# A change to a kernel

A Trainium2 kernel in Tile. Each change is traced through the code before it is run; then its result is given, and at the end why.

## The inputs

From the reference program:

~~~python
D_MODEL = 1024
BATCH = 1
SEQ = 512
DEPTH = 2
N_MIXERS = 4
D_FF = 2816
NORM_EPS = 1e-6
N_SUBLAYERS = 3
N_ADA = 3 * N_SUBLAYERS
POOL_WINDOWS = (2, 4, 8, 16)
POOL_GROUP = D_MODEL // len(POOL_WINDOWS)
POOL_MAX_W = max(POOL_WINDOWS)
FOX_HEADS = 16
FOX_HEAD_DIM = D_MODEL // FOX_HEADS
FOX_BLOCK = 128
S5_GROUP = 16
S5_GROUPS = D_MODEL // S5_GROUP
S5_STATE = 64
S5_DT_MIN = 1e-3
S5_DT_MAX = 1e-1
CONV_WIDTH = 3
LAYERS_PER_MIXER = tuple(len(range(m, DEPTH, N_MIXERS)) for m in range(N_MIXERS))
HEAD_DIM = 64
A_HEADS = 8
B_HEADS = 4
DILATED_CONFIGS = ((128, 1), (512, 4), (2048, 16))
MAX_WINDOW = 2048
Q_BLOCK = 128
A_WIDTH = A_HEADS * HEAD_DIM
B_QK_WIDTH = B_HEADS * 2 * HEAD_DIM
B_V_WIDTH = B_HEADS * 2 * HEAD_DIM
ATTN_IN = 3 * A_WIDTH + 2 * B_QK_WIDTH + B_V_WIDTH
ATTN_OUT = A_WIDTH + B_V_WIDTH
ATTN_SPLITS = (A_WIDTH, 2 * A_WIDTH, 3 * A_WIDTH, 3 * A_WIDTH + B_QK_WIDTH, 3 * A_WIDTH + 2 * B_QK_WIDTH)
LRU_WIDTH = D_MODEL
LRU_BLOCKS = 8
def setup_inputs(seed=0):
    out = dict(first_inputs(seed))
    for name, value in second_inputs(seed + 1).items():
        if name != "x":
            out[name + "_2"] = value
    return out
def setup_inputs(seed=0):
    import zlib
    import numpy as np
    out = dict(_drawn_inputs(seed))
    spreads = {}
    factors = {'norm_g': 3.893,
     'pool_scale': 3.228,
     'fox_q_gain': 8.0,
     'fox_k_gain': 8.0,
     'attn_norm_2': 3.626,
     'a_q_norm_2': 32.708,
     'a_k_norm_2': 40.372,
     'b_q_norm_2': 7.292,
     'b_k_norm_2': 7.352,
     'b_sub_norm_2': 157.857,
     'b_lam_q1_2': 32.448,
     'b_lam_k1_2': 200.0,
     'rec_norm_2': 20.439,
     'rec_conv_b_2': 13.783,
     'rec_gate_a_b_2': 58.646,
     'rec_gate_x_b_2': 57.278,
     'ffn_norm_2': 18.45,
     'ffn_conv_b_2': 31.924}
    for name, (base, spread) in spreads.items():
        noise = np.random.default_rng([zlib.crc32(name.encode()), seed]).standard_normal(out[name].shape)
        drawn = base * np.exp(spread * noise) if base else spread * noise
        out[name] = __import__('jax').numpy.asarray(drawn.astype(out[name].dtype))
    for name, factor in factors.items():
        out[name] = (out[name] * factor).astype(out[name].dtype)
    return out
~~~

## The kernel

This version passes the check below. Parts that the changes do not touch are left out, as marked.

~~~python
import math
import numpy as np
import concourse.bass as bass
from concourse import mybir
F32 = mybir.dt.float32
F32R = mybir.dt.float32r
BF16 = mybir.dt.bfloat16
I32 = mybir.dt.int32
AF = mybir.ActivationFunctionType
ALU = mybir.AluOpType
AX = mybir.AxisListType
P = 128
S = 512
NT = S // P
D = 1024
KD = D // P
# ... lines 17 to 19 left out
FDIM = 3072
CH = 8
NCHUNK = 501 + 16
FULL = [(0, S)]
HALVES = [(0, 256), (256, 512)]
# ... lines 25 to 35 left out
def f32(ap):
    return ap.bitcast(F32)
class Net:
    def __init__(self, tc, ins, out, pools):
        self.tc, self.nc, self.i, self.out = tc, tc.nc, ins, out
        self.con, self.wp, self.act, self.sm, self.ps, self.dr = pools
        self.order = []
# ... lines 43 to 58 stand in the diff
        return self.ps.tile([P, 512], F32, tag=tag, name=self.name(s))
    def vec(self, name, k=0, n=1):
        o = VOFF[name] + k
        return self.vecs[:, o:o + n]
    def weight(self, *desc):
        nc = self.nc
# ... lines 65 to 80 stand in the diff
        for d in descs:
            self.weight(*d)
        k = (len(self.order) - 1) % CH - 1
        return self.cur[0][:, k * P:(k + 2) * P], self.cur[1][:, k * P:(k + 2) * P]
    def mm3(self, out, w, x, start, stop):
        mm = self.nc.tensor.matmul
        mm(out, w[0], x[0], start=start, stop=False)
        mm(out, w[0], x[1], start=False, stop=False)
        mm(out, w[1], x[0], start=False, stop=stop)
# ... lines 90 to 113 stand in the diff
    def adaln_cols(self, l, s):
        a = self.small(KD, "ada_a")
        self.nc.vector.scalar_tensor_tensor(a, self.modcols(l, s, 1), 1.0, self.vec("norm_g", (l * 3 + s) * KD, KD),
                                            ALU.add, ALU.mult)
        return a, self.modcols(l, s, 0)
    def gate_cols(self, l, s, half):
        c = self.small(KD, "coef")
        nc = self.nc
        if half:
            nc.vector.tensor_scalar(c, self.modcols(l, s, 2), 0.5, 0.5, ALU.mult, ALU.add)
        else:
            nc.vector.tensor_scalar(c, self.modcols(l, s, 2), 1.0, None, ALU.add)
        return c
    def rstd(self, ss, w, n):
        nc = self.nc
        v, y, t = self.small(w, "v"), self.small(w, "y"), self.small(w, "t")
        nc.vector.tensor_scalar(v, ss, 1.0 / n, EPS, ALU.mult, ALU.add)
        nc.vector.tensor_scalar(y.bitcast(I32), v.bitcast(I32), -0.5, 1597463007, ALU.mult, ALU.add)
        for _ in range(3):
            nc.vector.tensor_tensor(t, y, y, ALU.mult)
            nc.vector.scalar_tensor_tensor(t, t, -0.5, v, ALU.mult, ALU.mult)
            nc.vector.scalar_tensor_tensor(y, t, 1.5, y, ALU.add, ALU.mult)
        return y
    def square(self, m, t0, t1, late):
        nc = self.nc
        if m == 0:
            if t0 == 0:
# ... lines 141 to 150 stand in the diff
        inserts = list(inserts)
        for c, fn in units:
            while inserts and t >= inserts[0][0]:
                inserts.pop(0)[1]()
            fn()
            t += c
        for _, fn in inserts:
            fn()
    def stat(self, hf):
        t0, t1 = HALVES[hf]
        nb = (t1 - t0) // P
        with self.tc.high_priority(offset=2 * NPRI):
            st = self.bank("s", "st")
            for b in range(nb):
                self.nc.tensor.matmul(st[:, b:b + 1], self.acc[:, t0 + b * P:t0 + (b + 1) * P], self.ones, start=True, stop=True)
            self.rs[hf] = self.rstd(st[:, :nb], nb, D)
    def spread(self, hf):
        t0, t1 = HALVES[hf]
        rb = self.bank("s", "rb")
        for b in range((t1 - t0) // P):
# ... lines 171 to 200 stand in the diff
        x = self.x[:, m, t0:t1]
        if coef is None:
            nc.vector.tensor_tensor(x, ps[:, t0:t1], x, ALU.add)
        else:
            nc.vector.scalar_tensor_tensor(x, ps[:, t0:t1], coef[:, m:m + 1], x, ALU.mult, ALU.add)
        if final == "norm":
            self.square(m, t0, t1, late)
        elif final == "out":
            nc.sync.dma_start(self.out[m][:, t0:t1], x)
    def project_out(self, xs, desc, coef, final, m0=0, tail=0):
        n = len(xs)
        for m in range(m0, KD - tail):
            ps = self.bank("mm")
            for k in range(n):
                self.mm3(ps, self.weight(*desc(k, m)), xs[k], k == 0, k == n - 1)
            self.residual(m, 0, S, ps, coef, final)
        ws, pss = {}, {}
        def unit(m, hf, k):
            t0, t1 = HALVES[hf]
# ... lines 220 to 226 stand in the diff
                with self.tc.high_priority(offset=2 * NPRI):
                    self.residual(m, t0, t1, ps, coef, final, late=True)
        return [[(0.33, lambda m=m, hf=hf, k=k: unit(m, hf, k)) for m in range(KD - tail, KD) for k in range(n)] for hf in range(2)]
    def project(self, xs, descs):
        pss = [self.bank("mm") for _ in descs]
        n = len(xs)
        for ps, desc in zip(pss, descs):
            for k in range(n):
                self.mm3(ps, self.weight(*desc(k)), xs[k], k == 0, k == n - 1)
        return pss
    def head_units(self, hn, descs, pss, halves=True):
        tags = ["mm", "o", "mm", "mm", "t", "t"]
        ws = {}
        def unit(j, k, hf):
            if k == 0 and hf != 1:
                pss.append(self.bank(tags[j]))
            if hf != 1:
                ws[j, k] = self.weight(*descs[j](k))
            t0, t1 = (0, S) if hf is None else HALVES[hf]
            self.mm3(pss[j][:, t0:t1], ws[j, k], (hn[k][0][:, t0:t1], hn[k][1][:, t0:t1]), k == 0, k == KD - 1)
        nj = range(len(descs))
        if not halves:
# ... lines 249 to 260 stand in the diff
        else:
            a, shift = self.adaln_cols(l, s)
            hn = self.boundary(tail, a, shift,
                               lambda hn: self.head_units(hn, [desc(q) for j in range(2) for q in (j, nj + j)], pss))
        for gi, g in enumerate(groups):
            hid = []
            for j in g:
                pg, pu = pss[2 * j:2 * j + 2] if 2 * j < len(pss) else self.project(hn, [desc(j), desc(nj + j)])
                y = self.slot()
                nc.scalar.activation(y, pg, AF.Silu)
                nc.vector.tensor_tensor(y, pu, y, ALU.mult)
                h, lo = self.slot(F32R), self.slot(F32R)
                self.split(y, h, lo)
                hid.append((h, lo))
            last = gi == len(groups) - 1
            if gi == 0:
                coef = self.gate_cols(l, s, True)
            tail = self.project_out(hid, lambda k, m, j0=g[0]: ("ffn_w_out", (l, f), j0 + k, m), coef,
                                    "norm" if last else None, tail=ntail if last else 0)
        return tail
    def begin(self, head):
        nc = self.nc
        for m in range(KD):
            self.square(m, 0, S, True)
        hn = [(self.slot(F32R, s="hn"), self.slot(F32R, s="ln")) for _ in range(KD)]
        units = head(hn)
        per = len(units) // KD
        a, shift = self.small(KD, "ada_a"), self.modcols(0, 0, 0)
        rbs = []
        for hf in range(2):
            self.stat(hf)
        for hf in range(2):
            rbs.append(self.spread(hf))
        self.pre, self.pool_subs = 0, True
        for k in range(KD):
            for comp in (1, 0):
# ... lines 297 to 303 stand in the diff
    def pool(self, tail):
        nc = self.nc
# ... lines 306 to 353 stand in the diff
        dm = df = 0.0
        k = 0
        for c, fn in main:
            fn()
            dm += c
            while k < len(fill) and df + 0.5 * fill[k][0] <= tf * dm / tm:
                df += fill[k][0]
                fill[k][1]()
                k += 1
        for _, fn in fill[k:]:
            fn()
    def proj_units(self, hn, desc, done):
        pss, ws = [], {}
        mm = self.nc.tensor.matmul
        def unit(k, b):
            if k == 0:
                pss.append(self.bank("mm"))
# ... lines 371 to 382 left out
    def v_units(self, hn, desc, out):
        vs = []
        out.append(lambda j, c, w: vs[j // 2][:, (j % 2) * 256 + c:(j % 2) * 256 + c + w])
        mm = self.nc.tensor.matmul
        def half(b):
            st = {}
            def unit(k):
                if k == 0:
                    st["ps"] = self.bank("mm")
                ps = st["ps"]
                wh, wl = self.weight2(desc(k))
                for i in range(2):
                    o, t = ps[:, i * 256:i * 256 + 256], (2 * b + i) * P
                    xh, xl = hn[k][0][:, t:t + P], hn[k][1][:, t:t + P]
                    mm(o, xh, wh, start=k == 0 and i == 0, stop=False)
                    mm(o, xh, wl, start=False, stop=False)
                    mm(o, xl, wh, start=False, stop=k == KD - 1 and i == 1)
                if k == KD - 1:
                    v = self.slot(s="v")
                    self.nc.scalar.copy(v, ps)
                    vs.append(v)
            return [(0.65, lambda k=k: unit(k)) for k in range(KD)]
        return [half(0), half(1)]
    def qk_units(self, hn, desc, gq, gk, out):
        nc = self.nc
        raws = []
        def done(pss):
            ss = self.small(16, "ss")
            for b, ps in enumerate(pss):
                sq = self.slot(s="sq")
# ... lines 413 to 415 left out
            for b, ps in enumerate(pss):
                raw = self.slot(s="qk")
# ... lines 418 to 420 left out
        def turn(b, g):
            t = self.bank("mm")
            for i in range(NT):
                c = (i % 2) * 256 + b * P
                nc.tensor.transpose(t[:, i * P:(i + 1) * P], raws[i // 2][:, c:c + P], self.ident)
            h, l = self.slot(F32R, s="qkh"), self.slot(F32R, s="qkl")
            nc.scalar.activation(h, t, AF.Identity, scale=g)
            nc.vector.scalar_tensor_tensor(l, t, g, f32(h), ALU.mult, ALU.subtract)
            out.append((h, l))
# ... lines 430 to 461 left out
    def value_units(self, ps, v, o, first, last):
        nc = self.nc
        pts = {}
        def turn(j):
            if j == 0:
                first()
            t = self.bank("t", "pt")
            for i in range(j, NT):
                nc.tensor.transpose(t[:, (i - j) * P:(i - j + 1) * P], ps[i][:, j * P:(j + 1) * P], self.ident)
            pt = self.pack(pts, NT - 1 - j)
            n = (NT - j) * P
            (nc.vector.tensor_copy if j == PTD else nc.scalar.copy)(pt[:, :n], t[:, :n])
# ... lines 474 to 490 left out
    def plain_pair(self, qk, bias2, masked, v, ots):
        nc = self.nc
        st = {}
        heads = []
        for hh in range(2):
# ... lines 496 to 501 left out
            def last(hh=hh):
                if hh == 0:
                    return
                ot = self.slot(s="ot")
                nc.vector.tensor_tensor(ot.rearrange("p (g e)->p g e", e=64), st["o"].rearrange("p (g e)->p g e", e=64),
                                        st["rc"].unsqueeze(2).broadcast_to([P, 8, 64]), ALU.mult)
                ots.append(ot)
            heads.append((self.score_units(qk, hh, lambda i, hh=hh: bias2()[hh](i), masked, ps, nrs),
                          self.value_units(ps, lambda j, hh=hh: v(j, hh),
                                           lambda i, hh=hh: st["o"].rearrange("p (i h e)->p i h e", i=NT, h=2)[:, i, hh, :],
                                           first, last)))
        return heads
    def diff_head(self, qk, bias, v, nlam, lam_init, ots):
        nc = self.nc
        p0, p1, n0, n1 = {}, {}, [], []
        st = {}
        def first():
            mix, rc = self.small(4, "mix"), self.small(4, "rc")
            nc.vector.reciprocal(mix, n1[1])
            nc.vector.scalar_tensor_tensor(mix, n0[1], nlam, mix, ALU.mult, ALU.mult)
            nc.vector.reciprocal(rc, n0[1])
            for i in range(NT):
                n = P * (i + 1)
# ... lines 525 to 536 stand in the diff
                                           ALU.mult, ALU.mult)
            ots.append(ot)
        s0, s1 = self.score_units(qk, 0, lambda i: bias()(i), False, p0, n0), self.score_units(qk, 1, lambda i: bias()(i), False, p1, n1)
        return [(s0 + s1, self.value_units(p0, v, lambda i: st["o"][:, i * P:(i + 1) * P], first, last))]
    def attend(self, tail, gain, shift, make, wo):
        st = {}
        def head(hn):
# ... lines 544 to 550 stand in the diff
        n = len(pairs)
        ots = []
        heads = [p["heads"](ots) for p in pairs]
        tv = []
        outs = []
        turn = lambda i: (0.43, lambda: self.out_units(ots[i], outs)[0][1]())
        for p in range(n):
            fill = []
            if p + 1 < n:
                qp, qt = pairs[p + 1]["qk"]
                fill += [u for kk in zip(*qp) for u in kk]
                if vq:
                    v = vq.pop(0)
                    fill += v[:LATE] + qt + v[LATE:]
                else:
                    units, rest = wo(outs)
                    fill = [turn(0)] + [u for i in range(1, p - 1) for u in fill[4 * i - 4:4 * i] + [turn(i)]]
# ... lines 568 to 585 stand in the diff
        return tail
    def fox(self, tail):
        nc = self.nc
        a, shift = self.adaln_cols(1, 1)
# ... lines 590 to 594 left out
        st = {}
        def gate(hn):
            pf = self.bank("mm")
            for k in range(KD):
                self.mm3(pf, self.weight(W, (0,), k, 24), hn[k], k == 0, k == KD - 1)
            z, e, mn = self.slot(), self.slot(), self.slot()
            nc.scalar.activation(z[:nh], pf[:nh], AF.Identity, bias=self.vec("fox_b_f")[:nh])
            nc.scalar.activation(e[:nh], z[:nh], AF.Abs)
            nc.scalar.activation(e[:nh], e[:nh], AF.Exp, scale=-1.0)
            nc.scalar.activation(e[:nh], e[:nh], AF.Ln, bias=1.0)
            nc.vector.tensor_scalar(mn[:nh], z[:nh], 0.0, None, ALU.min)
            nc.vector.tensor_tensor(e[:nh], e[:nh], mn[:nh], ALU.subtract)
            cum = self.slot(s="cum")
            nc.vector.tensor_tensor_scan(cum[:nh], self.ones[:nh].broadcast_to([nh, S]), e[:nh], 0.0, ALU.mult, ALU.add)
            st["cum"] = self.dr.tile([nh, S], F32, tag="cum", name=self.name("cumd"))
            nc.sync.dma_start(st["cum"], cum[:nh])
# ... lines 611 to 618 stand in the diff
        def make(hn):
            pairs, vout = [], []
            for p in range(8):
                qk = []
# ... lines 623 to 628 left out
                pairs.append(d)
            return pairs, [(5.2, lambda: gate(hn))]
        coef = self.gate_cols(1, 1, False)
        return self.attend(tail, a, shift, make, lambda outs: self.wo_units(outs, ("fox_w_o", (0,)), coef))
    def wo_units(self, outs, w, coef):
# ... lines 634 to 651 stand in the diff
        gs = {}
        for n in "ab":
            g = self.small(1, "gq")
            nc.vector.tensor_scalar(g, self.vec(f"{n}_q_norm_2"), 0.125, None, ALU.mult)
# ... lines 656 to 658 left out
        junk = self.slot()
        for t in range(2):
            nc.vector.tensor_tensor_reduce(junk[:, :64], lv[:, 128 * t:128 * t + 64], lv[:, 128 * t + 64:128 * t + 128],
                                           1.0, 0.0, ALU.mult, ALU.add, ls[:, t:t + 1])
        nc.scalar.activation(ls[:, :2], ls[:, :2], AF.Exp)
        nlam = self.small(1, "nlam")
        lam_init = 0.8 - 0.6 * math.exp(-0.3 * 0)
        nc.vector.tensor_tensor(nlam, ls[:, 1:2], ls[:, 0:1], ALU.subtract)
        nc.vector.tensor_scalar(nlam, nlam, -lam_init, None, ALU.add)
# ... lines 668 to 674 stand in the diff
            vout = []
            for p in range(8):
                qk = []
                d = dict(v=None)
# ... lines 679 to 685 left out
                if b:
                    d["heads"] = lambda ots, p=p, qk=qk, e=e: self.diff_head(
                        qk, lambda: toep(8 + e), lambda j: vout[p // 2](j, (p % 2) * P, P), nlam, lam_init, ots)
                else:
                    d["heads"] = lambda ots, p=p, qk=qk: self.plain_pair(
                        qk, lambda: [toep(2 * p), toep(2 * p + 1)], False, lambda j, hh: vout[p // 2](j, (p % 2) * P + hh * 64, 64), ots)
# ... lines 692 to 699 left out
        nc.scalar.activation(c, ps, AF.Identity, bias=bias, scale=tap(width - 1))
        for s in range(1, width):
            nc.vector.scalar_tensor_tensor(c[:, s:], ps[:, :S - s], tap(width - 1 - s), c[:, s:], ALU.mult, ALU.add)
    def conv_ffn(self, l, tail):
        nc = self.nc
        nj = FDIM // P
        desc = lambda j: lambda k: ("ffn_w_up_2", (l,), k, j)
        groups = [range(0, 12), range(12, nj)]
        ahead = []
        hn = self.boundary(tail, self.vec("ffn_norm_2", l * KD, KD), None,
                           lambda hn: self.head_units(hn, [desc(q) for j in range(2) for q in (j, nj + j)], ahead))
        for gi, g in enumerate(groups):
            hid = []
            for j in g:
                pss = ahead[2 * j:2 * j + 2] if j < 2 else self.project(hn, [desc(j), desc(nj + j)])
                cs = []
# ... lines 716 to 724 left out
            last = gi == len(groups) - 1
            final = None if not last else ("norm" if l == 0 else "out")
            tail = self.project_out(hid, lambda k, m, j0=g[0]: ("ffn_w_down_2", (l,), j0 + k, m), None, final,
                                    tail=2 if final == "norm" else 0)
# ... lines 729 to 734 left out
        nc.scalar.activation(e, e, AF.Exp, scale=-1.0)
# ... lines 736 to 748 left out
    def recurrent(self, tail):
# ... lines 750 to 754 left out
        ahead = []
        hn = self.boundary(tail, self.vec("rec_norm_2", 0, KD), None,
                           lambda hn: self.head_units(hn, [desc(KD + n) for n in range(4)], ahead))
        self.pool_subs = True
        xr, ys, ivs, sig = {}, {}, {}, []
        def conv(n, ps):
            x = self.slot(s="xr")
            self.conv_into(x, ps, "rec_conv_w_2", 0, KD, 4, self.vec("rec_conv_b_2", n), n)
            h, l = self.slot(F32R), self.slot(F32R)
            self.split(x, h, l)
            xr[n] = x, h, l
        def gates(n):
            x, h, l = xr.pop(n)
            pa, px = self.bank("t"), self.bank("t")
            y, iv = self.slot(s="ry"), self.slot(s="iv")
            self.mm3(pa, self.weight("rec_gate_a_w_2", (0, n), 0, 0), (h, l), True, True)
            self.mm3(px, self.weight("rec_gate_x_w_2", (0, n), 0, 0), (h, l), True, True)
            nc.scalar.activation(y, pa, AF.Sigmoid, bias=self.vec("rec_gate_a_b_2", n))
            sig.append(nc.scalar.activation(iv, px, AF.Sigmoid, bias=self.vec("rec_gate_x_b_2", n)))
# ... lines 774 to 806 stand in the diff
            nc.vector.scalar_tensor_tensor(u, a, 1.0, u, ALU.add, ALU.mult)
            nc.vector.tensor_tensor(u, u, ivs[n], ALU.mult)
            nc.vector.tensor_tensor_scan(ivs[n], a, u, 0.0, ALU.mult, ALU.add)
            nc.vector.tensor_tensor(u, ivs[n], pgs[n], ALU.mult)
            h, l = self.slot(F32R), self.slot(F32R)
            self.split(u, h, l)
            outs.append((h, l))
        tail = self.project_out(outs, lambda k, m: ("rec_w_out_2", (0,), k, m), None, "norm", tail=3)
        self.pool_subs = False
        return tail
    def load(self):
        nc, i, con = self.nc, self.i, self.con
        self.cond = [self.slot(s="cond") for _ in range(2)]
        for k, t in enumerate(self.cond):
            nc.sync.dma_start(t, i["c"][:, k * 512:(k + 1) * 512].broadcast_to([P, 512]))
# ... lines 822 to 835 left out
        self.rcnt = con.tile([P, 16], F32, name="rcnt")
        nc.sync.dma_start(self.rcnt, i["rcnt"])
        self.lamv = con.tile([P, 256], F32, name="lamv")
        nc.sync.dma_start(self.lamv, i["lamv"].broadcast_to([P, 256]))
        self.bsub = con.tile([P, P], F32, name="bsub")
        nc.sync.dma_start(self.bsub, i["b_sub_norm"].broadcast_to([P, P]))
        self.mod = con.tile([P, 144], F32, name="mod")
        self.ones = con.tile([P, 1], F32, name="ones")
        nc.vector.memset(self.ones, 1.0)
    def go(self):
        self.load()
# ... lines 847 to 853 stand in the diff
        self.ada_need(1, 0, (0, 1))
        t = self.ffn1(0, 2, t)
        self.ada_flush()
        self.ada_need(1, 0, (2,))
        self.ada_need(1, 1, (0, 1, 2))
        self.ada_need(1, 2, (0, 1, 2))
        t = self.ffn1(1, 0, t)
        self.ada_flush()
        t = self.fox(t)
        t = self.ffn1(1, 2, t)
# ... lines 864 to 868 left out
NPRI = 500
APRI = 0
MMB = 3
TB = 2
# ... lines 873 to 884 stand in the diff
            tc.tile_pool(name="act", bufs=ACTB) as act, \
            tc.tile_pool(name="sm", bufs=10) as sm, \
            tc.tile_pool(name="dr", bufs=1, space=bass.MemoryType.DRAM) as dr, \
            tc.tile_pool(name="pmm", bufs=MMB, space=bass.MemoryType.PSUM) as pmm, \
            tc.tile_pool(name="paux", bufs=2, space=bass.MemoryType.PSUM) as paux, \
            tc.tile_pool(name="pt", bufs=TB, space=bass.MemoryType.PSUM) as pt, \
            tc.tile_pool(name="po", bufs=1, space=bass.MemoryType.PSUM) as po:
        class Banks:
            def tile(self, shape, dt, tag, name):
                return {"mm": pmm, "s": paux, "t": pt, "o": po}[tag].tile(shape, dt, tag=tag, name=name)
        net = Net(tc, ins, out, (con, wp, act, sm, Banks(), dr))
        with tc.manual_schedule(engines={tc.nc.tensor.engine}):
            net.go()
        assert len(net.order) == NCHUNK * CH, len(net.order)
    return net.order
# ... lines 900 to 902 left out
def shape_constants():
# ... lines 904 to 908 left out
    toep = []
# ... lines 910 to 914 left out
    rcnt = np.broadcast_to(1.0 / np.arange(1, 17), (P, 16))
    f = lambda a: np.ascontiguousarray(a, dtype=np.float32)
    return dict(toep=f(np.stack(toep)), tri=f(tri), rcnt=f(rcnt), ident=np.eye(P, dtype=np.float32))
SHAPES = dict(wstream=(NCHUNK, P, CH * P), ada_t=(2, 9 * D, D), xt=(KD, P, S), c=(1, D), vecs=(P, NV),
# ... lines 919 to 943 left out
def kernel(**inputs):
# ... lines 945 to 948 left out
    ins = {k: nc.dram_tensor(f"in_{k}_dram", s, F32, kind="ExternalInput").ap() for k, s in SHAPES.items()}
    out = nc.dram_tensor("out_0_dram", (KD, P, S), F32, kind="ExternalOutput").ap()
    with tile.TileContext(nc) as tc:
        order = build(tc, ins, out)
# ... lines 953 to 956 left out
~~~

## The check

Each version is built for the chip and then run in the instruction-level simulator with its race detector on. The run must end, and the outputs must be finite and agree with the reference within bounds. A version can fail by a data race, a semaphore race, a deadlock, NaN or inf, wrong values, a read of memory that it has not written, or a refusal by the build. The simulator fills memory that was never written with NaN and refuses most reads of bytes that still belong to an earlier tile. Tile gives a tile its slot at its first write; tiles of one tag take their slots in the order in which the code first writes them, while other ready work may be reordered; a deadlock over slots is found when the kernel is built. The race detector takes semaphore waits and drains, with what follows from them, as order. Queue order serves between TensorE's matmuls and transposes, except in the row-tile case below; on another engine it does not order a compute instruction's write after an earlier compute instruction's read, whatever the distance. It also counts as data races, when nothing orders them, two engines on one PSUM bank and 32-partition quadrant, reads included; two matmuls from different row tiles of one tiling mode into one bank and quadrant; and two Pool instructions in which different Q7 cores both read or both write the same 16 partitions, the cores being counted from each operand's start partition. A wait on an engine's compute instruction covers its earlier compute instructions. Most reads of SBUF or PSUM bytes last written under another tensor's name are refused, padding included.

## Change 1, to the kernel above

~~~diff
--- before.py
+++ after.py
@@ -43,16 +43,21 @@
         self.cur = None
         self.ada_q = []
         self.pool_subs = False
+        self.quiet = 0
+        self.ada_wait = []
         self.pre = PRE
         self.rs = {}
         self.n = 0
     def name(self, s):
         self.n += 1
         return f"{s}_{self.n}"
-    def slot(self, dt=F32, w=512, s="a"):
-        return self.act.tile([P, w], dt, tag="act", name=self.name(s))
-    def ahead(self, tag):
-        return self.act.tile([P, S], F32, tag=tag, name=self.name(tag), bufs=FBB)
+    def slot(self, dt=F32, s="a"):
+        return self.act.tile([P, S], dt, tag="act", name=self.name(s))
+    def half(self, s, tag="half"):
+        return self.act.tile([P, 256], F32, tag=tag, name=self.name(s), bufs=HB if tag == "half" else QB)
+    def ahead(self, s):
+        t = self.wp.tile([P, 2 * S], F32, tag="ada", name=self.name(s), bufs=ADAB)
+        return t[:, :S], t[:, S:]
     def small(self, w, s="s"):
         return self.sm.tile([P, w], F32, tag=f"sm{w}", name=self.name(s))
     def bank(self, tag, s="ps"):
@@ -65,16 +70,22 @@
         n = len(self.order)
         c, k = divmod(n, CH)
         if k == 0:
+            quiet = (self.quiet > 0) + (self.quiet > NCHUNK)
             with self.tc.high_priority(offset=self.pre):
                 raw = self.wp.tile([P, CH * P], F32, tag="raw", name=self.name("raw"), bufs=RAWB)
                 h = self.wp.tile([P, CH * P], F32R, tag="wh", name=self.name("wh"), bufs=WB)
                 l = self.wp.tile([P, CH * P], F32R, tag="wl", name=self.name("wl"), bufs=WB)
                 nc.sync.dma_start(raw, self.i["wstream"][c])
                 nc.scalar.activation(h, raw, AF.Copy)
-                (nc.gpsimd if self.pool_subs else nc.vector).tensor_tensor(l, raw, f32(h), ALU.subtract)
+                (nc.gpsimd if self.pool_subs or quiet == 1 else nc.vector).tensor_tensor(l, raw, f32(h), ALU.subtract)
             self.cur = (h, l)
-            if self.ada_q:
-                self.ada_tile(*self.ada_q.pop(0))
+            if quiet:
+                self.quiet -= 1
+            elif self.ada_q or self.ada_wait:
+                if len(self.ada_wait) > 1 or not self.ada_q:
+                    self.ada_dot(*self.ada_wait.pop(0))
+                if self.ada_q:
+                    self.ada_wait.append(self.ada_load(*self.ada_q.pop(0)))
         self.order.append(desc)
         return self.cur[0][:, k * P:(k + 1) * P], self.cur[1][:, k * P:(k + 1) * P]
     def weight2(self, descs):
@@ -90,24 +101,30 @@
     def split(self, y, h, l, hbias=None):
         self.nc.scalar.activation(h, y, AF.Copy)
         self.nc.vector.tensor_tensor(l, y, f32(h), ALU.subtract)
-    def ada_tile(self, l, s, comp, k):
-        nc = self.nc
-        col = (l * 9 + s * 3 + comp) * KD + k
-        raw = self.wp.tile([P, D], F32, tag="raw", name=self.name("raw"), bufs=RAWB)
-        nc.sync.dma_start(raw, self.i["ada_t"][l, ((s * 3 + comp) * KD + k) * P:((s * 3 + comp) * KD + k + 1) * P, :])
+    def ada_load(self, l, s, comp, k):
+        raw = self.wp.tile([P, D], F32, tag="ada", name=self.name("ada"), bufs=ADAB)
+        self.nc.sync.dma_start(raw, self.i["ada_t"][l, ((s * 3 + comp) * KD + k) * P:((s * 3 + comp) * KD + k + 1) * P, :])
+        return raw, (l * 9 + s * 3 + comp) * KD + k
+    def ada_dot(self, raw, col):
+        nc = self.nc
         init = self.vec("ada_b", col)
         for t in range(2):
             r = raw[:, t * 512:(t + 1) * 512]
             with self.tc.high_priority(offset=APRI if self.pre else 0):
                 nc.vector.tensor_tensor_reduce(r, r, self.cond[t], 1.0, init, ALU.mult, ALU.add, self.mod[:, col:col + 1])
             init = self.mod[:, col:col + 1]
+    def ada_tile(self, *q):
+        self.ada_dot(*self.ada_load(*q))
     def ada_need(self, l, s, comps):
         for comp in comps:
             for k in range(KD):
                 self.ada_q.append((l, s, comp, k))
     def ada_flush(self):
-        while self.ada_q:
-            self.ada_tile(*self.ada_q.pop(0))
+        while self.ada_q or self.ada_wait:
+            if self.ada_q:
+                self.ada_wait.append(self.ada_load(*self.ada_q.pop(0)))
+            if len(self.ada_wait) > 1 or not self.ada_q:
+                self.ada_dot(*self.ada_wait.pop(0))
     def modcols(self, l, s, comp):
         o = (l * 9 + s * 3 + comp) * KD
         return self.mod[:, o:o + KD]
@@ -141,10 +158,11 @@
                 self.acc = self.slot(s="acc")
             nc.scalar.activation(self.acc[:, t0:t1], self.x[:, 0, t0:t1], AF.Square)
             return
-        sq = self.slot(s="sq")
-        nc.scalar.activation(sq[:, :t1 - t0], self.x[:, m, t0:t1], AF.Square)
+        sq = self.half("sq", "hsq") if t1 - t0 <= 256 else self.slot(s="sq")
+        a = nc.scalar.activation(sq[:, :t1 - t0], self.x[:, m, t0:t1], AF.Square)
         eng = nc.vector if late else nc.gpsimd
-        eng.tensor_tensor(self.acc[:, t0:t1], self.acc[:, t0:t1], sq[:, :t1 - t0], ALU.add)
+        b = eng.tensor_tensor(self.acc[:, t0:t1], self.acc[:, t0:t1], sq[:, :t1 - t0], ALU.add)
+        self.squared = a, b
     @staticmethod
     def run(units, inserts=()):
         t = 0.0
@@ -171,30 +189,52 @@
             self.nc.tensor.matmul(rb[:, b * P:(b + 1) * P], self.rs[hf][:, b:b + 1].broadcast_to([P, P]), self.ident,
                                   start=True, stop=True)
         return rb
-    def apply(self, k, hf, rb, gain, shift, hn):
-        nc = self.nc
+    def scaled(self, k, hf, rb, gain):
         t0, t1 = HALVES[hf]
-        w = t1 - t0
-        y = self.slot(s="yn")[:, :w]
-        nc.vector.scalar_tensor_tensor(y, self.x[:, k, t0:t1], gain[:, k:k + 1], rb[:, :w], ALU.mult, ALU.mult)
+        y = self.half("yn")
+        return y, self.nc.vector.scalar_tensor_tensor(y, self.x[:, k, t0:t1], gain[:, k:k + 1], rb[:, :t1 - t0], ALU.mult, ALU.mult)
+    def parts(self, k, hf, y, shift, hn):
+        nc = self.nc
+        t0, t1 = HALVES[hf]
         h, l = hn[k][0][:, t0:t1], hn[k][1][:, t0:t1]
         if shift is None:
             self.split(y, h, l)
         else:
             nc.scalar.activation(h, y, AF.Identity, bias=shift[:, k:k + 1])
             nc.vector.scalar_tensor_tensor(l, y, shift[:, k:k + 1], f32(h), ALU.add, ALU.subtract)
-    def norm_half(self, hf, gain, shift, hn):
+    def norm_half(self, hf, gain, shift, hn, ks=range(KD)):
         with self.tc.high_priority(offset=NPRI):
-            rb = self.spread(hf)
-            for k in range(KD):
-                self.apply(k, hf, rb, gain, shift, hn)
+            if ks[0] == 0:
+                self.rb = self.spread(hf)
+            prev = None
+            for k in ks:
+                y = self.scaled(k, hf, self.rb, gain)
+                if prev is not None:
+                    with self.tc.issue_after(y[1].ins):
+                        self.parts(*prev, shift, hn)
+                prev = k, hf, y[0]
+            self.parts(*prev, shift, hn)
     def boundary(self, tail, gain, shift, head):
         hn = [(self.slot(F32R, s="hn"), self.slot(F32R, s="ln")) for _ in range(KD)]
         h0, h1 = head(hn)
+        self.quiet = NCHUNK * (1 + (len(tail) > 2))
         self.run(tail[0])
-        self.run(tail[1], [(SA, lambda: self.stat(0)), (SB, lambda: self.norm_half(0, gain, shift, hn))])
-        self.run(h0, [(SA, lambda: self.stat(1)), (SB, lambda: self.norm_half(1, gain, shift, hn))])
+        if len(tail) > 2:
+            self.stat(0)
+            self.norm_half(0, gain, shift, hn)
+            self.run(h0[:PH])
+            self.run(tail[1])
+            self.run(h0[PH:], [(SA2, lambda: self.stat(1)), (SB2, lambda: self.norm_half(1, gain, shift, hn))])
+            self.run(h1)
+            self.quiet = QN
+            return hn
+        self.run(tail[1], [(SA, lambda: self.stat(0)), (SB, lambda: self.norm_half(0, gain, shift, hn, range(K0)))])
+        a, b = self.squared
+        with self.tc.issue_after(a.ins), self.tc.issue_after(b.ins):
+            self.norm_half(0, gain, shift, hn, range(K0, KD))
+        self.run(h0, [(SA1, lambda: self.stat(1)), (SB1, lambda: self.norm_half(1, gain, shift, hn))])
         self.run(h1)
+        self.quiet = QN
         return hn
     def residual(self, m, t0, t1, ps, coef, final, late=False):
         nc = self.nc
@@ -220,7 +260,7 @@
             if hf == 0:
                 ws[m, k] = self.weight(*desc(k, m))
             if (m, hf) not in pss:
-                pss[m, hf] = pss[m, 1 - hf] = self.bank("o" if m == KD - 4 else "mm")
+                pss[m, hf] = pss[m, 1 - hf] = self.bank({KD - 4: "o", KD - 5: "t", KD - 6: "t"}.get(m, "mm"))
             ps = pss[m, hf]
             self.mm3(ps[:, t0:t1], ws[m, k], (xs[k][0][:, t0:t1], xs[k][1][:, t0:t1]), k == 0, k == n - 1)
             if k == n - 1:
@@ -249,12 +289,14 @@
             return [(0.65, lambda j=j, k=k: unit(j, k, None)) for k in range(KD) for j in nj], []
         return ([(0.33, lambda j=j, k=k: unit(j, k, 0)) for k in range(KD) for j in nj],
                 [(0.33, lambda j=j, k=k: unit(j, k, 1)) for j in nj for k in range(KD)])
-    def ffn1(self, l, s, tail, ntail=2):
+    def ffn1(self, l, s, tail, ntail=None):
+        ntail = ntail or NT
         nc = self.nc
         f = s // 2
         nj = DFF // P
         desc = lambda j: lambda k: ("ffn_w_in", (l, f), k, j)
-        groups = [range(0, 11), range(11, nj)]
+        ng = G1 if tail is None else G2
+        groups = [range(0, ng), range(ng, nj)]
         pss = []
         if tail is None:
             hn = self.begin(lambda hn: self.head_units(hn, [desc(q) for j in range(3) for q in (j, nj + j)], pss, False)[0])
@@ -297,7 +339,7 @@
                 self.ada_tile(0, 0, comp, k)
             nc.vector.scalar_tensor_tensor(a[:, k:k + 1], self.modcols(0, 0, 1)[:, k:k + 1], 1.0, self.vec("norm_g", k), ALU.add, ALU.mult)
             for hf in range(2):
-                self.apply(k, hf, rbs[hf], a, shift, hn)
+                self.parts(k, hf, self.scaled(k, hf, rbs[hf], a)[0], shift, hn)
             self.run(units[k * per:(k + 1) * per])
         self.pre, self.pool_subs = PRE, False
         return hn
@@ -306,48 +348,69 @@
         a, shift = self.adaln_cols(0, 1)
         coef = self.gate_cols(0, 1, False)
         nc.vector.tensor_tensor(coef, coef, self.vec("pool_scale", 0, KD), ALU.mult)
-        ys = [self.slot(s="py") for _ in range(KD)]
-        cs = [self.slot(s="pc") for _ in range(KD)]
         xs = [(self.slot(F32R, s="ph"), self.slot(F32R, s="pl")) for _ in range(KD)]
+        carry = {}
         def windows(hf):
             t0, t1 = HALVES[hf]
             w = t1 - t0
             rb = self.spread(hf)
-            for k in range(KD):
+            ys, cs, ds, last = {}, {}, {}, [None]
+            def dve(fn, *args):
+                if last[0] is None:
+                    last[0] = fn(*args)
+                else:
+                    with self.tc.issue_after(last[0].ins):
+                        last[0] = fn(*args)
+            def scaled(k):
+                s = self.slot(s="py")
+                ys[k], cs[k] = s[:, :w], s[:, w:]
+                dve(nc.vector.scalar_tensor_tensor, ys[k], self.x[:, k, t0:t1], a[:, k:k + 1], rb[:, :w], ALU.mult, ALU.mult)
+                nc.scalar.activation(ys[k], ys[k], AF.Identity, bias=shift[:, k:k + 1])
+            def sums(k):
                 y, c = ys[k], cs[k]
-                nc.vector.scalar_tensor_tensor(y[:, t0:t1], self.x[:, k, t0:t1], a[:, k:k + 1], rb[:, :w], ALU.mult, ALU.mult)
-                nc.scalar.activation(y[:, t0:t1], y[:, t0:t1], AF.Identity, bias=shift[:, k:k + 1])
-                nc.vector.tensor_tensor_scan(c[:, t0:t1], self.ones.broadcast_to([P, w]), y[:, t0:t1],
-                                             c[:, t0 - 1:t0] if hf else 0.0, ALU.mult, ALU.add)
                 n = 2 << (k // 2)
-                d = self.slot(s="pd")
-                b = 0
-                if hf == 0:
-                    b = n
-                    nc.vector.tensor_tensor(d[:, :n], c[:, :n], self.rcnt[:, :n], ALU.mult)
-                    nc.vector.tensor_tensor(d[:, :n], d[:, :n], y[:, :n], ALU.subtract)
-                nc.gpsimd.tensor_tensor(d[:, b:w], c[:, t0 + b:t1], c[:, t0 + b - n:t1 - n], ALU.subtract)
-                nc.vector.scalar_tensor_tensor(d[:, b:w], d[:, b:w], 1.0 / n, y[:, t0 + b:t1], ALU.mult, ALU.subtract)
+                dve(nc.vector.tensor_tensor_scan, c, self.ones.broadcast_to([P, w]), y,
+                    carry[k][:, w - 1:w] if hf else 0.0, ALU.mult, ALU.add)
+                ds[k] = d = self.half("pd")
+                if hf:
+                    nc.gpsimd.tensor_tensor(d[:, :n], c[:, :n], carry[k][:, w - n:], ALU.subtract)
+                else:
+                    carry[k] = c
+                    dve(nc.vector.tensor_tensor, d[:, :n], c[:, :n], self.rcnt[:, :n], ALU.mult)
+                nc.gpsimd.tensor_tensor(d[:, n:], c[:, n:], c[:, :w - n], ALU.subtract)
+            def means(k):
+                y, d = ys[k], ds[k]
+                n = 2 << (k // 2)
+                b = 0 if hf else n
+                if b:
+                    dve(nc.vector.tensor_tensor, d[:, :n], d[:, :n], y[:, :n], ALU.subtract)
+                dve(nc.vector.scalar_tensor_tensor, d[:, b:], d[:, b:], 1.0 / n, y[:, b:], ALU.mult, ALU.subtract)
                 h, l = (t[:, t0:t1] for t in xs[k])
-                self.split(d[:, :w], h, l)
+                nc.scalar.activation(h, d, AF.Copy)
+                (nc.gpsimd if PL else nc.vector).tensor_tensor(l, d, f32(h), ALU.subtract)
+            with self.tc.high_priority(offset=NPRI):
+                for t in range(KD + 5):
+                    for fn, lag in ((means, 4), (sums, 2), (scaled, 0)):
+                        if 0 <= t - lag < KD:
+                            fn(t - lag)
         pss, ws = {}, {}
         def unit(m, hf):
             g, e = divmod(m, 2)
             t0, t1 = HALVES[hf]
             if hf == 0:
-                pss[m] = {}
                 for k in range(2):
                     ws[m, k] = self.weight("pool_w", (0, g), k, e)
-            ps = self.bank("mm")
+            ps = self.bank("t" if hf else "mm")
             for k in range(2):
                 x = xs[2 * g + k]
                 self.mm3(ps[:, t0:t1], ws[m, k], (x[0][:, t0:t1], x[1][:, t0:t1]), k == 0, k == 1)
             with self.tc.high_priority(offset=2 * NPRI):
                 self.residual(m, t0, t1, ps, coef, "norm", late=True)
+        self.quiet = 2 * NCHUNK if PQ else NCHUNK
         self.run(tail[0])
         self.run(tail[1], [(SA, lambda: self.stat(0)), (SB, lambda: windows(0))])
         u = [[(0.66, lambda m=m, hf=hf: unit(m, hf)) for m in range(KD)] for hf in range(2)]
-        return ([(0.2, lambda: self.stat(1))] + u[0][:4] + [(0.4, lambda: windows(1))] + u[0][4:], u[1])
+        return [(0.2, lambda: self.stat(1))] + u[0][:PW] + [(0.4, lambda: windows(1))] + u[0][PW:], u[1], True
     @staticmethod
     def weave(main, fill):
         tm, tf = sum(c for c, _ in main) or 1.0, sum(c for c, _ in fill)
@@ -525,12 +588,13 @@
                 nc.vector.scalar_tensor_tensor(p0[i][:, :n], p1[i][:, :n], mix[:, i:i + 1], p0[i][:, :n], ALU.mult, ALU.add)
             st["o"], st["rc"] = self.bank("o"), rc
         def last():
-            ot, sq = self.slot(s="ot"), self.slot(s="osq")
+            ot = self.slot(s="ot")
             o3, ot3 = (u.rearrange("p (i e)->p i e", i=NT) for u in (st["o"], ot))
             nc.vector.tensor_tensor(ot3, o3, st["rc"].unsqueeze(2).broadcast_to([P, NT, P]), ALU.mult)
-            nc.gpsimd.tensor_tensor(sq, ot, ot, ALU.mult)
             ss = self.small(4, "oss")
-            nc.vector.tensor_reduce(ss, sq.rearrange("p (i e)->p i e", i=NT), AX.X, ALU.add)
+            for i in range(NT):
+                sq = self.half("osq")[:, :P]
+                nc.vector.tensor_tensor_reduce(sq, ot3[:, i, :], ot3[:, i, :], 1.0, 0.0, ALU.mult, ALU.add, ss[:, i:i + 1])
             r = self.rstd(ss, 4, 2 * 64)
             nc.vector.tensor_tensor(ot3, ot3, r.unsqueeze(2).broadcast_to([P, NT, P]), ALU.mult)
             nc.vector.scalar_tensor_tensor(ot3, ot3, 1.0 - lam_init, self.bsub.unsqueeze(1).broadcast_to([P, NT, P]),
@@ -544,7 +608,7 @@
             st["pairs"], st["extra"] = make(hn)
             st["vq"] = [h for p in st["pairs"] if p["v"] for h in p["v"]]
             qp, st["qt"] = st["pairs"][0]["qk"]
-            return qp[0] + st["vq"].pop(0), qp[1] + st["vq"].pop(0) + st["extra"] + st["qt"]
+            return qp[0] + st["vq"].pop(0), qp[1] + st["extra"] + st["vq"].pop(0) + st["qt"]
         self.boundary(tail, gain, shift, head)
         self.pool_subs = PSUB
         pairs, vq = st["pairs"], st["vq"]
@@ -568,18 +632,23 @@
                     fill += units(0, range(0, p - 1)) + qt
             else:
                 k = len(outs)
-                fill = [turn(i) for i in range(k, n - 2)] + units(0, range(k, n - 2)) + units(1, range(n - 2))
-                more = units(2, range(n - 2)) + [turn(n - 2)] + [u for m in range(3) for u in units(m, [n - 2])]
+                late = range(k, n - 2)
+                fill = units(1, range(k)) + [turn(i) for i in late] + units(0, late) + units(1, late)
+                more = [turn(n - 2)] + [u for m in range(3) for u in units(m, [n - 2])]
             main = []
             for su, vu in heads[p]:
                 if len(su) == 4:
                     order = [(su, 0), (tv, 0), (su, 1), (tv, 1), (su, 2), (tv, 2), (tv, 3), (su, 3), (tv, 4), (tv, 5), (tv, 6), (tv, 7)]
                 else:
-                    order = [x for i in range(8) for x in ((su, i), (tv, i))]
+                    order = [x for i in range(8 + DS) for x in ((su, i), (tv, i - DS)) if x[1] >= 0]
                 main += [l[i] for l, i in order if i < len(l)]
                 tv = vu
-            self.weave(main, fill)
+            pf = PFE if p == n - 1 else PF0 if p == 0 else PF
+            self.run(fill[:pf])
+            self.weave(main, fill[pf:])
+        self.run(units(2, range(n - 2)))
         self.weave(tv, more)
+        self.run([u for m in (3, 4) for u in units(m, range(n - 1))])
         turn(n - 1)[1]()
         tail = rest(outs)
         self.pool_subs = False
@@ -611,8 +680,7 @@
         def biases(p):
             if ("b", p) not in st:
                 st["b", p] = []
-                for head in (2 * p, 2 * p + 1):
-                    b = self.ahead("fb")
+                for head, b in zip((2 * p, 2 * p + 1), self.ahead("fb")):
                     nc.sync.dma_start(b, st["cum"][head:head + 1, :].broadcast_to([P, S]))
                     st["b", p].append(lambda i, b=b: b[:, :P * (i + 1)])
             return st["b", p]
@@ -634,18 +702,20 @@
         pss = {}
         def unit(m, k):
             if k == 0:
-                pss[m] = self.bank("mm")
+                pss[m] = self.bank("mm" if m < 3 else "s")
             self.mm3(pss[m], self.weight(*w, k, m), outs[k], k == 0, k == KD - 1)
         def rest(outs):
-            for m in range(3):
+            for m in range(5):
                 unit(m, KD - 1)
                 self.residual(m, 0, S, pss[m], coef, "norm")
-            return self.project_out(outs, lambda k, m: (*w, k, m), coef, "norm", m0=3, tail=3)
+            return self.project_out(outs, lambda k, m: (*w, k, m), coef, "norm", m0=5, tail=3)
         return lambda m, ks: [(0.65, lambda m=m, k=k: unit(m, k)) for k in ks], rest
     def toeplitz(self, h):
-        b = self.ahead("fb")
-        self.nc.sync.dma_start(b, self.i["toep"][h])
-        return lambda i: b[:, S - P * (i + 1):]
+        r = []
+        for e, b in enumerate(self.ahead("fb")):
+            self.nc.sync.dma_start(b, self.i["toep"][h + e])
+            r.append(lambda i, b=b: b[:, S - P * (i + 1):])
+        return r
     def hybrid(self, tail):
         nc = self.nc
         W = "attn_w_in_2"
@@ -668,7 +738,7 @@
         st = {}
         def toep(h):
             if h not in st:
-                st[h] = self.toeplitz(h)
+                st[h], st[h + 1] = self.toeplitz(h)
             return st[h]
         def make(hn):
             pairs = []
@@ -774,33 +844,47 @@
             nc.vector.tensor_scalar(y, y, sp8[:, n:n + 1], None, ALU.mult)
             nc.vector.tensor_tensor(iv, iv, x, ALU.mult)
             ys[n], ivs[n] = y, iv
+        aa = []
+        for n in range(KD):
+            if n < 2 * ADAB:
+                if n % 2 == 0:
+                    aa += self.ahead("la")
+            else:
+                aa.append(self.slot(s="la"))
+        def decays():
+            last = sig[-1]
+            with tc.issue_after(last.ins):
+                for n in range(KD):
+                    nc.scalar.activation(aa[n], ys[n], AF.Exp, scale=-1.0)
+                    last = nc.scalar.activation(ys[n], ys[n], AF.Tanh, scale=0.5)
+            with tc.issue_after(last.ins):
+                for n in range(KD):
+                    last = nc.scalar.activation(ys[n], ys[n], AF.Sqrt)
+            return last
         for n in range(4):
             conv(n, ahead[n])
         for n in range(4, KD):
             conv(n, self.project(hn, [desc(KD + n)])[0])
-            for g in ((0, 1), (2, 3), (4,), (5,))[n - 4]:
+            for g in GA[n - 4]:
                 gates(g)
         pgs = []
         for n in range(KD):
             (ps,) = self.project(hn, [desc(n)])
-            if n < 2:
-                gates(6 + n)
-            g = self.slot(s="gate")
-            nc.scalar.copy(g, ps)
+            for g in GB[n]:
+                gates(g)
+            if len(sig) == KD and n >= GN:
+                if n == GN:
+                    last = decays()
+                    with tc.issue_after(last.ins):
+                        for g in pgs:
+                            nc.scalar.activation(g, g, AF.Gelu_apprx_tanh)
+                g = self.slot(s="gate")
+                with tc.issue_after(last.ins):
+                    nc.scalar.activation(g, ps, AF.Gelu_apprx_tanh)
+            else:
+                g = self.slot(s="gate")
+                nc.scalar.copy(g, ps)
             pgs.append(g)
-        aa, last = [], sig[-1]
-        with tc.issue_after(last.ins):
-            for n in range(KD):
-                a = self.slot(s="la")
-                nc.scalar.activation(a, ys[n], AF.Exp, scale=-1.0)
-                last = nc.scalar.activation(ys[n], ys[n], AF.Tanh, scale=0.5)
-                aa.append(a)
-        with tc.issue_after(last.ins):
-            for n in range(KD):
-                last = nc.scalar.activation(ys[n], ys[n], AF.Sqrt)
-        with tc.issue_after(last.ins):
-            for n in range(KD):
-                nc.scalar.activation(pgs[n], pgs[n], AF.Gelu_apprx_tanh)
         outs = []
         for n in range(KD):
             u, a = ys[n], aa[n]
@@ -847,7 +931,7 @@
         self.ada_need(0, 0, (2,))
         self.ada_need(0, 1, (0, 1, 2))
         self.ada_need(0, 2, (0, 1))
-        t = self.ffn1(0, 0, None, ntail=4)
+        t = self.ffn1(0, 0, None, ntail=NT0)
         self.ada_flush()
         t = self.pool(t)
         self.ada_need(0, 2, (2,))
@@ -873,12 +957,35 @@
 LATE = 6
 PTD = 2
 PSUB = True
-RAWB = 4
+RAWB = 3
 WB = 7
-ACTB = 50
-FBB = 4
+ACTB = 48
 SA = 1.6
 SB = 5.0
+SA1 = 2.6
+SB1 = 6.5
+K0 = 2
+QN = 3
+PF = 0
+PF0 = 4
+PFE = 3
+DS = 2
+HB = 5
+QB = 3
+PQ = 1
+PL = 0
+PW = 4
+PH = 16
+SA2 = 1.0
+SB2 = 4.6
+G1 = 13
+G2 = 11
+NT = 2
+NT0 = 5
+GN = 4
+GA = ((), (0,), (1, 2), (3,))
+GB = ((4, 5), (6, 7), (), (), (), (), (), ())
+ADAB = 3
 def build(tc, ins, out):
     with tc.tile_pool(name="con", bufs=1) as con, \
             tc.tile_pool(name="wp", bufs=4) as wp, \
~~~

### Trace

1. The hunks in order.
- Constructor: `quiet`, `ada_wait`; `slot` loses `w`; `half` adds tags "half" and "hsq"; `ahead` becomes a [P, 1024] tile of `wp`, tag "ada", split in two.
- `weight`: the Pool or Vector choice and the adaLN queue depend on `quiet`.
- `ada_tile` splits into `ada_load` and `ada_dot`; `ada_flush` follows.
- `square`: half tiles, records `self.squared`.
- `apply` becomes `scaled` and `parts`; `norm_half` takes `ks`; `boundary` has two paths.
- `project_out`: tail banks "o", "t", "t", "mm".
- `ffn1`: `ntail = ntail or NT`, groups from `G1`/`G2`.
- `begin` and `pool`: the windows are pipelined with half tiles.
- `diff_head.last`: one `tensor_tensor_reduce` over `ot3[:, i, :]` for each `i` in `range(NT)`.
- `attend`, `wo_units`: new orders, banks "s" for m = 3, 4.
- `toeplitz`, `biases`: pairs of tables in one "ada" tile.
- `recurrent`: `aa` taken early, `decays`, `GA`, `GB`, `GN`.
- `go`: `ntail=NT0`.
- Constants: pool depths, and new lines, among them `NT = 2`.

2. The adaLN queue. The first trip has `ada_wait` empty and `ada_q` full, so it only loads. The second loads again (length 1 is not > 1). The third dots the oldest and then loads. At most two tiles wait, against `ADAB = 3`. `ada_flush` loads before it dots, so it can hold three for a moment, then dots one; on the last trip `not self.ada_q` drains the rest, one per loop. Each `ada_dot` reads the `raw` that its own load wrote. Closed by `bufs=ADAB`.

3. Does `quiet` lose adaLN work? While it is positive only `quiet -= 1` runs; `boundary` ends with `self.quiet = QN`, 3. Leftover entries are drained by the `ada_flush` calls in `go`. Pool's subtract reads `raw` and `h`, both SBUF, so it is legal there.

4. `norm_half` in pieces. `range(K0)` is k = 0, 1; `ks[0] == 0` makes `self.rb`. The second call starts at k = 2 and reuses that bank. For k = 0 `prev` is None; for k = 1 the Vector instruction in `parts` of k = 0 is queued behind `scaled` of k = 1; the last `parts` follows the loop. All eight columns get both parts. `self.squared` is set by the tail's late `square` for m > 0, before `a, b = self.squared` is read.

5. Tail banks with `NT0 = 5`: `KD - tail` is 3, so units run m = 3 to 7. m = 4 takes "o", m = 3 takes "t", and 5, 6, 7 take the three "mm" slots. `ntail or NT` for the other calls intends 2, so m = 6 and 7 on "mm". The ffn groups are 13 and 9 units or 11 and 11, so the count of `weight` calls is unchanged.

6. Pool windows. For hf = 0, n = 2 << (k // 2): k = 0 gives 2, k = 7 gives 16. `d[:, :n]` is written from `c` and `rcnt` (16 wide), `d[:, n:]` by Pool from `c[:, n:] - c[:, :w - n]`. For hf = 1 the first n come from `carry[k][:, w - n:]`, and the scan seed is `carry[k][:, w - 1:w]`. `means` at lag 4 covers all 256 columns. At most three `pd` tiles are live against `HB = 5`. At t = 12 `means(8)` is skipped by the bound; `means(7)` falls at t = 11. The arithmetic closes.

7. The name `NT`. The file head has `NT = S // P`, which is 4, at module level. The diff adds, also at module level and later in the file, `NT = 2` between `G2 = 11` and `NT0 = 5`. Is one of them local? Neither is; both are plain assignments outside any function or class. A function body looks its global up when it is called, and `net.go()` runs after the whole module has been read. So every method sees 2, including those that mean the number of 128-row blocks.

8. Who uses it as the block count? In `qk_units.turn`, `for i in range(NT)` now transposes blocks 0 and 1 only, filling `t[:, 0:256]`, while `nc.scalar.activation(h, t, AF.Identity, scale=g)` still reads all 512 columns. Run, that would read PSUM columns that this tile never had written. It needs a finished build, however.

9. In `plain_pair` the output view is `st["o"].rearrange("p (i h e)->p i h e", i=NT, h=2)[:, i, hh, :]`. With i = 4 the last axis is 512 / 8 = 64, the width of `v(j, hh)`. With 2 it is 512 / 4 = 128, against a 64-wide value operand. The matmul that joins them is in left-out lines, so whether fox already stops there is not rested on.

10. In `diff_head.last` the lines are printed in full. `o3, ot3` are split with `i=NT`: each is [P, 2, 256]. The next line multiplies by `st["rc"].unsqueeze(2).broadcast_to([P, NT, P])`. `rc` is `self.small(4, "rc")`, so the unsqueezed view is [P, 4, 1], asked to become [P, 2, 128]. An axis of 4 cannot broadcast to 2. Even granting that, [P, 2, 128] does not match [P, 2, 256]. The new reduce would also pair `half("osq")[:, :P]`, 128 wide, with `ot3[:, i, :]`, 256 wide. Could a left-out line restore 4? `last` has no local `NT`, and the constants after `G2` are shown through `ADAB`. The gap in the function above it only feeds the tile contents, not this name.

11. Is `diff_head` reached? `hybrid` makes it for its `b` pairs among 8, and the attention of the second half uses it. The tracing is Python, so the mismatch is raised while the kernel is being built, before scheduling looks for slot cycles and before the simulator sees step 8's read.

12. Remaining places. `ada_need` indices are unchanged. In `recurrent`, `aa` takes three "ada" tiles for n = 0 to 5 and slots for 6 and 7; `GA` and `GB` give gates 0 to 7 once each, and `len(sig) == KD` holds from n = 1, so `decays` runs at `GN = 4`. `wo_units` uses three "mm" and two "s" banks, matching the pool depths 3 and 2. SBUF: raw −4 KiB, ada +12, act −4, "fb" −8, half +5, hsq +3, a net growth of 4 KiB; the constant pool's size is partly left out, so no total is formed.

13. Weighing. The certain fault on every schedule is the overwritten `NT`: the shapes in `diff_head.last` cannot agree, and possibly a matmul in fox fails earlier in the same tracing. The unwritten PSUM read of step 8 would follow only if the build finished. The forecast is a refusal by the build over operand shapes.

Verdict before the run: the build refuses it (chance of passing: 3 in 100).

### Result

The version was refused by the build.

~~~text
AssertionError: matmul output free dimension mismatch: expected 64 (rhs free dimension), but got 128
  line 648, in attend: self.weave(main, fill[pf:])
  line 420, in weave: fn()
  line 543, in <lambda>: + [(0.21 * (i + 1), lambda i=i: unit(i)) for i in range(NT)])
  line 539, in unit: nc.tensor.matmul(o(i), pts[NT - 1 - j][:, (i - j) * P:(i - j + 1) * P], v(j), start=j == 0, stop=j == i)
~~~

## Trying a fix

Steps 7 and 9 found it: `NT = 2` replaces the block count 4, so `plain_pair` views its bank with a last axis of 512 / 4 = 128, the message's output dimension, against the 64 columns of `v(j)`. The tail count needs its own value, apart from `NT`.

~~~diff
--- before.py
+++ after.py
@@ -291,5 +291,5 @@
                 [(0.33, lambda j=j, k=k: unit(j, k, 1)) for j in nj for k in range(KD)])
     def ffn1(self, l, s, tail, ntail=None):
-        ntail = ntail or NT
+        ntail = ntail or 2
         nc = self.nc
         f = s // 2
@@ -981,5 +981,4 @@
 G1 = 13
 G2 = 11
-NT = 2
 NT0 = 5
 GN = 4
~~~

With the overwrite gone every method sees 4 blocks again, so the views in `plain_pair` and `diff_head` fit their operands, while `ffn1` still defaults to a tail of 2 and the first call keeps `NT0 = 5`. No count or space total moves. The build stopped inside fox, so slot order, the SBUF total with `ADAB = 3` and `ACTB = 48`, and the new `recurrent` order stay untested; one of them may hide a second fault. Chance of passing: 77 in 100.

The patched version passed the check.

The patched version passes the check, though it was not run on a chip. The patch cures the fault: `NT` is the block count again, and every part of the change stays, including the short default tail. It gives up only the named constant for that tail, now a literal 2 in `ffn1`. The pass also clears the slot order and memory total that the forecast left open. That the build "stopped inside fox" is inferred from the order of calls in `go`; the message names `attend`.

## Why change 1 failed

The rule that a matmul's output free size equals that of its right operand comes from the message. The lookup in step 7 brings the view in `plain_pair` under it. Before the change, the file head's `NT = S // P` was the only value these methods could see, and it kept that view as wide as its value operand.

On a chip. The build refuses this version, so no program exists and nothing reaches a chip.

On a chip. The build refuses this version, so no program exists and nothing reaches a chip.

The trace in hindsight. Step 7 decided it, and it holds. Step 9 computed the exact sizes, and the result settles its doubt about the plain heads' matmul. Step 10 rested on `diff_head.last` instead; its clash follows from the printed lines, but the build stopped earlier, in a plain head, so no run shows it. Steps 8 and 10 named further effects of the same rebinding; the patched version, with `NT` back at 4, has neither.

To carry over. When a change adds a module-level tuning constant, search the whole file for an existing global of that name, since functions defined earlier read the new value when they are called.
